# A change to a kernel

A Trainium2 kernel in raw Bass. Each change is traced through the code before it is run; then its result is given, and at the end why.

## The inputs

From the reference program:

~~~python
D_MODEL = 1024
BATCH = 1
SEQ = 256
DEPTH = 1
PLE_DIM = 256
MIX_WIDTH = D_MODEL
GDN_WIDTH = MIX_WIDTH // 2
HGRN_WIDTH = MIX_WIDTH - GDN_WIDTH
HEAD_DIM = 128
GDN_HEADS = GDN_WIDTH // HEAD_DIM
HGRN_HEADS = HGRN_WIDTH // HEAD_DIM
CONV_WIDTH = 4
GDN_CHUNK = 64
HGRN_CHUNK = 16
D_FF = 4 * D_MODEL
EPS = 1e-6
OFF_GDN_QKV = 0
OFF_GDN_Z = OFF_GDN_QKV + 3 * GDN_WIDTH
OFF_GDN_A = OFF_GDN_Z + GDN_WIDTH
OFF_GDN_B = OFF_GDN_A + GDN_HEADS
OFF_HG_F = OFF_GDN_B + GDN_HEADS
OFF_HG_I = OFF_HG_F + HGRN_WIDTH
OFF_HG_Q = OFF_HG_I + HGRN_WIDTH
OFF_HG_G = OFF_HG_Q + HGRN_WIDTH
IN_COLS = OFF_HG_G + HGRN_WIDTH
N_META = 16
D_MIX = D_MODEL
D_SC = D_MIX // 2
D_CF = D_MIX - D_SC
N_GROUPS_SC = 8
N_GROUPS_CF = 8
SC_WIDTH = 3
CF_WIDTH = 31
D_IN = 3 * D_SC + 2 * D_CF
PEER_HEADS = 8
PEER_N_KEYS = 128
PEER_N_EXPERTS = PEER_N_KEYS * PEER_N_KEYS
PEER_D_KEY = 256
PEER_D_HALF = PEER_D_KEY // 2
PEER_TOPK = 16
PEER_CHUNK = 256
_drawn_inputs = setup_inputs
def setup_inputs(seed=0):
    out = dict(first_inputs(seed))
    for name, value in second_inputs(seed + 1).items():
        if name != "x":
            out[name + "_2"] = value
    return out
def setup_inputs(seed=0):
    import zlib
    import numpy as np
    out = dict(_drawn_inputs(seed))
    spreads = {}
    factors = {'gdn_a_log': 3.465,
     'gdn_dt_bias': 7.044,
     'gdn_norm': 3.982,
     'hgrn_norm': 3.323,
     'post_mix_norm': 2.894,
     'pre_mlp_norm': 3.158,
     'post_mlp_norm': 9.367,
     'ple_norm': 17.365,
     'norm_mix_g_2': 3.244,
     'cf_conv_b_2': 10.276,
     'cf_ln_g_2': 26.144,
     'cf_ln_b_2': 25.012,
     'out_norm_g_sc_2': 29.18,
     'out_norm_g_cf_2': 25.795,
     'norm_ffn_g_2': 19.804,
     'final_norm_g_2': 8.018}
    for name, (base, spread) in spreads.items():
        noise = np.random.default_rng([zlib.crc32(name.encode()), seed]).standard_normal(out[name].shape)
        drawn = base * np.exp(spread * noise) if base else spread * noise
        out[name] = __import__('jax').numpy.asarray(drawn.astype(out[name].dtype))
    for name, factor in factors.items():
        out[name] = (out[name] * factor).astype(out[name].dtype)
    return out
~~~

## The kernel

This version passes the check below. Parts that the changes do not touch are left out, as marked.

~~~python
from contextlib import ExitStack
import concourse.bass as bass
from concourse import mybir
F32 = mybir.dt.float32
U32 = mybir.dt.uint32
F32R = mybir.dt.float32r
BF16 = mybir.dt.bfloat16
ALU = mybir.AluOpType
ACT = mybir.ActivationFunctionType
AX_X = mybir.AxisListType.X
P = 128
D = 1024
T = 256
NT = T // P
KD = D // P
HALF = 512
NH = 4
NC = NH * NT
META = 16
FF = 4096
EPS = 1e-6
SC_TAPS, CF_TAPS, GDN_TAPS = 3, 31, 4
# ... lines 23 to 30 left out
S = 2
# ... lines 32 to 38 left out
G_QKV = TILES_FQ
# ... lines 40 to 45 left out
G_GATE = G_PLE + 2
G_IN2 = G_GATE + 8
G_OUT2 = G_IN2 + 20
G_WQ = G_OUT2 + 8
# ... lines 50 to 53 left out
PEER_BODY = 4
G_V = G_PEER + N_KEYS
ROUTED = 56
U_EXP = 44
# ... lines 58 to 63 stand in the diff
_at = 0
for _name, _n in (("pre_mix", 8), ("head_norm", 2), ("pre_mlp", 8), ("mix2", 8), ("ffn2", 8),
                  ("gdn_conv", 12 * GDN_TAPS), ("sc_conv", 4 * SC_TAPS), ("cf_conv", 4 * CF_TAPS),
                  ("cf_b", 4), ("ln_g", 4), ("ln_b", 4), ("on_sc", 4), ("on_cf", 4)):
    COLS[_name] = _at
    _at += _n
NCOLS = _at
C_IDENT, C_ONES, C_TRI, C_LAST = 0, 128, 256, 384
# ... lines 72 to 77 left out
C_NEGHALF = C_IOTA16 + 16
C_EPS = C_NEGHALF + 16
NCONST = C_EPS + 1
def two_stack_kernel(nc, x_in, pT_in, consts_in, cols_in, rows_in, small_in, wab_in, meta_in,
                     stream_in, out):
    ctx = ExitStack()
    with ctx:
        def sb(name, shape, dt=F32):
            return ctx.enter_context(nc.sbuf_tensor(name, shape, dt))
        def sem(name):
            return ctx.enter_context(nc.semaphore(name))
# ... lines 89 to 98 left out
        cols = sb("cols", [P, NCOLS])
# ... lines 100 to 106 left out
        bank = [ctx.enter_context(nc.psum_tensor(f"bank{b}", [P, HALF], F32)) for b in range(8)]
        taken = [0]
        def area(*shape):
            n = 1
            for s in shape:
                n *= s
            a = arena[:, taken[0]:taken[0] + n]
            taken[0] += n
            assert taken[0] <= ARENA, taken[0]
            if len(shape) == 2:
                return a.rearrange("p (a b) -> p a b", a=shape[0])
            if len(shape) == 3:
                return a.rearrange("p (a b c) -> p a b c", a=shape[0], b=shape[1])
            if len(shape) == 4:
                return a.rearrange("p (a b c d) -> p a b c d", a=shape[0], b=shape[1], c=shape[2])
            return a
# ... lines 123 to 162 left out
        for l in range(1, LEVELS):
            at = sum(NC * P >> n for n in range(1, l))
            totals.append(tot[:, at:at + (NC * P >> l)])
# ... lines 166 to 169 left out
        state = arena[:, hg + 2 * D:hg + 2 * D + HALF]
        qs = arena[:, hg + 2 * D + HALF:hg + 3 * D]
# ... lines 172 to 178 left out
        pT = area(2, T)
        pT_hi, pT_lo = split_area("pT", 2, T)
        gsig = area(NT, D)
        hn_meta = area(D)
# ... lines 183 to 198 stand in the diff
        u_free = 84
        taken[0] = max(taken[0], u_free * T)
        scores = area(NT * NHH, N_KEYS)
        scores2 = area(N_KEYS)
# ... lines 203 to 215 left out
        ident = consts[:, C_IDENT:C_IDENT + P]
        ones = consts[:, C_ONES:C_ONES + P]
        iota = consts[:, C_IOTA:C_IOTA + P]
        iota16 = consts[:, C_IOTA16:C_IOTA16 + TOPK]
        neghalf = consts[:, C_NEGHALF:C_NEGHALF + 16]
        eps_col = consts[:, C_EPS:C_EPS + 1]
# ... lines 222 to 249 left out
        def col(name, i):
            return cols[:, COLS[name] + i:COLS[name] + i + 1]
# ... lines 252 to 266 left out
        logs = sb("logs", [P, 32])
        lnk, lnb, gplus, gbeta = (logs[:, 8 * n:8 * n + 8] for n in range(4))
        mstat = sb("mstat", [P, 96])
# ... lines 270 to 273 left out
        rqs = mstat[:, 64:72]
        ssq = [mstat[:, 72:76], mstat[:, 76:80]]
        ms = [mstat[:, 80:82], mstat[:, 82:84]]
# ... lines 277 to 282 stand in the diff
        hi_used = sem("hi_used")
        tiles_done = sem("tiles_done")
        front_in = sem("front_in")
# ... lines 286 to 290 left out
        act_step, dve_step, pool_step = sem("act_step"), sem("dve_step"), sem("pool_step")
# ... lines 292 to 295 left out
        tr_hi, tr_lo = sem("tr_hi"), sem("tr_lo")
# ... lines 297 to 320 left out
        scaled_out, gsig_out = sem("scaled_out"), sem("gsig_out")
        meta_sq, meta_rstd, meta_n, meta_full, meta_out, meta_in_hT = (
            sem("meta_sq"), sem("meta_rstd"), sem("meta_n"), sem("meta_full"), sem("meta_out"), sem("meta_in_hT"))
# ... lines 324 to 331 stand in the diff
            sem("pk_full"), sem("pk_out"), sem("hot1_ready"), sem("hot2_ready"), sem("g_full"), sem("w_out"))
        gel_out, wgt_out, peer_full = sem("gel_out"), sem("wgt_out"), sem("peer_full")
        hot1_eq, late_out = sem("hot1_eq"), sem("late_out")
# ... lines 335 to 341 stand in the diff
            for s in range(R):
                sp_eng.dma_start(ring[:, s, :], stream_in[s]).then_inc(slot_full[s], 16)
            with sp_eng.Fori(1, G_END // R) as i:
                for s in range(R):
                    sp_eng.wait_ge(lo_done, i * R + (s - R + 1))
                    sp_eng.dma_start(ring[:, s, :], stream_in[bass.ds(i * R + s, 1), :, :].rearrange("a p n -> p (a n)"))\
                          .then_inc(slot_full[s], 16)
            for s in range(PAD):
                sp_eng.wait_ge(lo_done, G_END + s - R + 1)
# ... lines 351 to 355 left out
        def _(pe):
            def tile(g):
                pe.wait_ge(hi_done, g + 1)
                return g % S, g + 1
            def product(o, a, b, first, last):
                nc.tensor.matmul(o, a[0], b[0], start=first, stop=False)
                nc.tensor.matmul(o, a[0], b[1], start=False, stop=False)
                return nc.tensor.matmul(o, a[1], b[0], start=False, stop=last)
# ... lines 364 to 367 left out
            def hT_block(n, k):
                pe.wait_ge(tr_lo, KD * n + k + 1)
            def transposes(n):
                src = transposed[n]
# ... lines 372 to 381 left out
            def passes(w, outs, stage_wait=None):
                slot, low = w
                for low_part in (False, True):
                    if low_part:
                        mm.then_inc(hi_used, 1)
                        pe.wait_ge(lo_done, low)
                    for o, x, part, tile_is_lhs, first, last in outs:
                        for xp in ((x[0],) if low_part else x):
                            wp = (w_lo if low_part else w_hi)[:, slot, part]
                            a, b = (wp, xp) if tile_is_lhs else (xp, wp)
                            if stage_wait is not None and not low_part and xp is x[0]:
# ... lines 393 to 395 left out
                mm.then_inc(tiles_done, 1)
                return mm
            def out_block(w, o, cols_of, stage=None):
                blocks = iter(range(KD))
# ... lines 400 to 402 left out
            def row_tile(w, lhs_of, b0, first, last):
                passes(w, [(bank[b0 + 2 * t + c][:, :], lhs_of(t), slice(c * HALF, (c + 1) * HALF), False, first, last)
                           for t in range(NT) for c in range(2)])
            def rows_out(g0, n, lhs, b0=0, stage=None):
                for k in range(n):
                    w = tile(g0 + k)
                    if stage is not None:
                        hT_block(stage, k)
                    row_tile(w, lambda t: lhs(k, t), b0, k == 0, k == n - 1)
# ... lines 412 to 588 left out
            with pe.Fori(0, MLP_ROUNDS) as i:
# ... lines 590 to 594 left out
                for m in range(8):
# ... lines 596 to 598 left out
                    row_tile((s, i * 16 + (G_MLP + 8 + m + 1)),
# ... lines 600 to 603 left out
            rows_out(G_PLE, 2, lambda k, t: (pT_hi[:, k, t * P:(t + 1) * P], pT_lo[:, k, t * P:(t + 1) * P]), 4)
            transposes(3)
            pe.wait_ge(scaled_out, 12)
            rows_out(G_GATE, 8, hT_lhs, 4, stage=3)
            transposes(4)
            pe.wait_ge(meta_in_hT, 1)
            def taken_in2(j):
                if j < 8:
                    pe.wait_ge(gg_out if j % 2 == 0 else u_out, j // 2 + 1)
                else:
                    pe.wait_ge((cg_out, m_out, bg_out)[(j - 8) % 3], (j - 8) // 3 + 1)
            for m in range(20):
                w = tile(G_IN2 + m)
                if m >= 4:
# ... lines 618 to 639 stand in the diff
                if m >= 4:
                    pe.wait_ge(qT_out, m - 3)
                out_block(w, bank[4 + m % 4][:, 0:T], slice(0, T), 5 if m == 0 else None)
            pe.wait_ge(qT_out, NHH)
            for n in range(2):
                slot, low = tile(G_KEYS + n)
                pe.wait_ge(lo_done, low)
                for t in range(NT):
                    for q in range(8):
                        hh, kq = 8 * n + q, slice(q * P, (q + 1) * P)
                        o = bank[4 * t + hh // 4][:, (hh % 4) * P:(hh % 4 + 1) * P]
                        tt = slice(t * P, (t + 1) * P)
# ... lines 652 to 655 left out
                mm.then_inc(tiles_done, 1)
# ... lines 657 to 705 left out
        def _(act):
            steps = [0]
            def link(ins):
                ins.then_inc(act_step, 1)
                steps[0] += 1
                act.wait_ge(act_step, steps[0])
# ... lines 712 to 719 left out
            def his(g0, n):
                for g in range(g0, g0 + n):
                    hi(g + S)
            def halves(buf):
                return [buf[:, t, c * HALF:(c + 1) * HALF] for t in range(NT) for c in range(2)]
            def blocks_out(n):
                for k in range(KD):
                    if k % 2 == 0:
                        act.wait_ge(tr_full, 4 * n + k // 2 + 1)
                    src = bank[k // 2][:, (k % 2) * T:(k % 2 + 1) * T]
# ... lines 730 to 755 left out
            for m in range(8):
                hi(m + S)
                act.wait_ge(tiles_done, m + 1)
                src = bank[4 + m % 4][:, 0:T]
# ... lines 760 to 767 left out
            for m in range(12):
# ... lines 769 to 771 left out
                nc.scalar.activation(conv[:, m, :], bank[4 + (G_QKV + m) % 4][:, 0:T], ACT.Copy,
                                     scale=cols[:, w + 3:w + 4]).then_inc(tap_out, 1)
# ... lines 774 to 811 left out
            for hd in range(NH):
                ins = nc.scalar.activation(tailc[:, hd:hd + 1], bank[1][:, 40 + 2 * hd:41 + 2 * hd], ACT.Exp,
                                           bias=cc(nadj, 2 * hd))
# ... lines 815 to 823 left out
            nc.scalar.activation(attX.rearrange("p h n -> p (h n)"), bank[0][:, :], ACT.Copy).then_inc(attx_out, 1)
# ... lines 825 to 828 left out
            act.wait_ge(tiles_done, G_Z + 4)
# ... lines 830 to 836 left out
            act.wait_ge(tiles_done, G_G + 4)
# ... lines 838 to 841 left out
            for hd in range(NH):
                ins = nc.scalar.activation(ktail[:, hd, :], bank[2][:, hd * P:(hd + 1) * P], ACT.Copy,
                                           scale=cc(tailc, hd))
            ins.then_inc(kt_out, 1)
            for l in range(1, LEVELS):
                for b in range(2):
                    act.wait_ge(t_full, 2 * (l - 1) + b + 1)
                    nc.scalar.activation(quad(tsb, b), bank4(b), ACT.Copy).then_inc(t_out, 1)
                if l <= NT:
                    act.wait_ge(ob_full, 1)
                    nc.scalar.activation(osb[:, l - 1, NH:8, :], bank4(5 + l), ACT.Copy).then_inc(ob_out, 1)
            act.wait_ge(st_full, 1)
            nc.scalar.activation(state, bank[2][:, :], ACT.Copy).then_inc(st_out, 1)
# ... lines 855 to 862 left out
            act.wait_ge(tiles_done, G_OUT + 8)
# ... lines 864 to 867 left out
            with act.Fori(0, MLP_ROUNDS) as i:
                for m in range(8):
                    hi(G_MLP + m + S, i, 16)
                    act.wait_ge(tiles_done, i * 16 + (G_MLP + m + 1))
# ... lines 872 to 876 left out
            nc.scalar.activation(pT_hi[:, :, :], pT, ACT.Copy).then_inc(pT_high, 1)
            his(G_PLE, 2)
            act.wait_ge(mlp_full, 1)
            squares(3, [bank[q][:, :] for q in range(4)])
            act.wait_ge(tiles_done, G_PLE + 2)
            squares(4, [bank[4 + q][:, :] for q in range(4)])
            blocks_out(3)
            his(G_GATE, 8)
            act.wait_ge(tiles_done, G_GATE + 8)
            for t in range(NT):
                for c in range(2):
                    nc.scalar.activation(gsig[:, t, c * HALF:(c + 1) * HALF], bank[4 + 2 * t + c][:, :], ACT.Sigmoid)\
# ... lines 889 to 937 stand in the diff
                his(G_WQ + m, 1)
                act.wait_ge(tiles_done, G_WQ + m + 1)
                nc.scalar.activation(qT_hi[:, m, :], bank[4 + m % 4][:, 0:T], ACT.Copy).then_inc(qT_high, 1)
            his(G_KEYS, 2)
            act.wait_ge(tiles_done, G_KEYS + 2)
            for b in range(8):
                nc.scalar.activation(scores[:, 4 * b:4 * b + 4, :], bank4(b), ACT.Copy)\
                    .then_inc(sc_out, 1)
            def gelu_rounds(first, last):
                with act.Fori(first, last) as i:
                    for j in range(PEER_BODY):
                        g = G_PEER + j
                        hi(g + S, i, PEER_BODY)
                        act.wait_ge(tiles_done, i * PEER_BODY + (g + 1))
# ... lines 952 to 958 left out
            def gelu_split(e, gated):
                hi(G_PEER + e + S)
                act.wait_ge(tiles_done, G_PEER + e + 1)
                src = bank[4 + e % 4]
# ... lines 963 to 969 left out
            def gate_rows(s):
                act.wait_ge(hot1_eq, s + 1)
                for n in range(4):
                    ins = nc.scalar.activation(hot1[:, s % 2, n, :], hot1[:, s % 2, n, :], ACT.Copy,
                                               scale=idxT[:, 2, 4 * s + n:4 * s + n + 1])
# ... lines 975 to 982 left out
            def wgt_high(j, at):
                nc.scalar.activation(wgt_hi[:, j % 2, :], act_all[:, at, :], ACT.Copy).then_inc(wgt_step, 1)
# ... lines 985 to 988 left out
            with act.Fori(0, N_KEYS // PEER_BODY - 1) as i:
                for j in range(PEER_BODY):
                    hi(G_V + j + S, i, PEER_BODY)
                    act.wait_ge(tiles_done, i * PEER_BODY + (G_V + j + 1))
                    nc.scalar.activation(wgt_hi[:, j % 2, :],
                                         act_all[:, bass.ds(i * PEER_BODY + (j + 2), 1), :].rearrange("p a t -> p (a t)"),
                                         ACT.Copy).then_inc(wgt_step, 1)
            for n in range(N_KEYS - PEER_BODY, N_KEYS):
                hi(G_V + n + S)
                if n + 2 < N_KEYS:
                    act.wait_ge(tiles_done, G_V + n + 1)
# ... lines 1000 to 1005 left out
        def _(pool):
            steps = [0]
            def link(ins):
                ins.then_inc(pool_step, 1)
                steps[0] += 1
                pool.wait_ge(pool_step, steps[0])
            def inv_rms(n):
# ... lines 1013 to 1016 left out
                nc.gpsimd.tensor_tensor(rstd[n % 2], ms[n % 2], neghalf[:, 0:NT], ALU.pow).then_inc(rstd_done, 1)
# ... lines 1018 to 1020 left out
            link(nc.gpsimd.tensor_scalar(mss[0:META, 1:2], mss[0:META, 0:1], 1.0 / D, EPS, ALU.mult, ALU.add))
            nc.gpsimd.tensor_tensor(mss[0:META, 2:3], mss[0:META, 1:2], neghalf[0:META, 0:1], ALU.pow)\
# ... lines 1023 to 1030 left out
            nc.gpsimd.tensor_tensor(rqk, rqk, neghalf, ALU.pow).then_inc(rqk_done, 1)
# ... lines 1032 to 1037 left out
                nc.gpsimd.tensor_tensor(levels[l % 2], lmat, over(consts[:, C_MASK + l * P:C_MASK + (l + 1) * P], NC),
                                        ALU.mult).then_inc(lvl_ready, 1)
            pool.wait_ge(hsum_done, 1)
            link(nc.gpsimd.tensor_scalar(hsum, hsum, 1.0 / P, EPS, ALU.mult, ALU.add))
# ... lines 1042 to 1053 stand in the diff
                pool.wait_ge(tiles_done, round_ * PEER_BODY + (g - S + 1))
                nc.gpsimd.tensor_tensor(w_lo[:, g % S, :], ring[:, g % R, :], w_hi[:, g % S, :].bitcast(F32),
                                        ALU.subtract).then_inc(lo_done, 1)
            pool.wait_ge(lo_done, G_PEER + S)
# ... lines 1058 to 1064 left out
        def _(dve):
            steps = [0]
            def link(ins):
                ins.then_inc(dve_step, 1)
                steps[0] += 1
                dve.wait_ge(dve_step, steps[0])
# ... lines 1071 to 1075 left out
            def blocks_out(n):
                for k in range(KD):
                    if k % 2 == 0:
                        dve.wait_ge(tr_hi, KD * n + k + 2)
                    src = bank[k // 2][:, (k % 2) * T:(k % 2 + 1) * T]
                    o = slice(hT_at[n], hT_at[n] + T)
                    nc.vector.scalar_tensor_tensor(hT_lo[:, k, o], src, block_scale(n, k), hT_hi[:, k, o].bitcast(F32),
                                                   ALU.mult, ALU.subtract).then_inc(tr_lo, 1)
            def lo(g, round_=0, per=0):
                dve.wait_ge(hi_done, round_ * per + (g + 1))
                if g >= S:
                    dve.wait_ge(tiles_done, round_ * per + (g - S + 1))
                nc.vector.tensor_tensor(w_lo[:, g % S, :], ring[:, g % R, :], w_hi[:, g % S, :].bitcast(F32),
                                        ALU.subtract).then_inc(lo_done, 1)
            def los(g0, n):
                for g in range(g0, g0 + n):
                    lo(g + S)
# ... lines 1093 to 1101 left out
            def add_rows(src):
                for t in range(NT):
                    nc.vector.tensor_tensor(h[:, t, :], h[:, t, :], src[:, t, :], ALU.add).then_inc(added, 1)
# ... lines 1105 to 1122 left out
            for m in range(12):
                lo(G_QKV + m + S)
                dve.wait_ge(tiles_done, G_QKV + m + 1)
                src = bank[4 + (G_QKV + m) % 4][:, 0:T]
# ... lines 1127 to 1237 left out
            for b in range(2):
                nc.vector.tensor_tensor(quad(yinv, b), over(ident, 4), bank4(b), ALU.subtract).then_inc(xy_ready, 1)
# ... lines 1240 to 1249 left out
            for l in range(1, LEVELS):
                s = 1 << l
                for b in range(2):
# ... lines 1253 to 1256 left out
                    nc.vector.tensor_tensor(x, x, dx, ALU.subtract).then_inc(xy_ready, 1)
# ... lines 1258 to 1299 left out
            dve.sem_inc(mid_out, 2)
            with dve.Fori(0, MLP_ROUNDS) as i:
                for m in range(8):
# ... lines 1303 to 1309 left out
                    nc.vector.tensor_tensor(mid_lo[:, m, :], mid[:, m % 2, :], mid_hi[:, m, :].bitcast(F32),
                                            ALU.subtract).then_inc(mid_out, 1)
# ... lines 1312 to 1314 left out
            nc.vector.tensor_tensor(pT_lo[:, :, :], pT, pT_hi[:, :, :].bitcast(F32), ALU.subtract).then_inc(pT_split, 1)
            los(G_PLE, 2)
            scaled_rows(3, 0, 1, post)
            add_rows(post)
            for t in range(NT):
                dve.wait_ge(added, 3 + t)
                dve.sem_inc(normed_done, 1)
            scaled_rows(4, 4, 2, emb)
            blocks_out(3)
            los(G_GATE, 8)
# ... lines 1325 to 1328 left out
            dve.wait_ge(tiles_done, G_GATE + 8)
            link(nc.vector.tensor_copy(hT_hi[:, :, 0:META], metaT[:, :, :]))
            nc.vector.tensor_tensor(hT_lo[:, :, 0:META], metaT[:, :, :], hT_hi[:, :, 0:META].bitcast(F32), ALU.subtract)\
                .then_inc(meta_in_hT, 1)
            nc.vector.memset(upad[:, :, 0:14], 0.0)
# ... lines 1334 to 1411 stand in the diff
            blocks_out(5)
            for m in range(NHH):
                los(G_WQ + m, 1)
                dve.wait_ge(qT_high, m + 1)
                nc.vector.tensor_tensor(qT_lo[:, m, :], bank[4 + m % 4][:, 0:T], qT_hi[:, m, :].bitcast(F32),
                                        ALU.subtract).then_inc(qT_out, 1)
            los(G_KEYS, 2)
# ... lines 1419 to 1424 left out
            def row(buf, at):
                return buf[:, bass.ds(at, 1), :].rearrange("p a n -> p (a n)")
# ... lines 1427 to 1441 left out
            for t in range(NT):
                for j, (op, arg) in enumerate(((ALU.logical_shift_right, 4), (ALU.bitwise_and, 15))):
# ... lines 1444 to 1446 left out
                    key = idxf[:, t, :, :].rearrange("p (h two) k -> p h two k", two=2)[:, :, j, :]
# ... lines 1448 to 1465 left out
            dve.sem_inc(pk_out, 1)
# ... lines 1467 to 1494 left out
            dve.wait_ge(lo_done, G_V + S)
# ... lines 1496 to 1540 left out
def _layout(np, a):
# ... lines 1542 to 1554 left out
    for at, name in ((G_I, "i"), (G_Z, "z"), (G_G, "g")):
# ... lines 1556 to 1572 left out
    def taps(w):
        return w.reshape(w.shape[0], -1, P).transpose(2, 1, 0).reshape(P, -1)
    cols = np.concatenate([
# ... lines 1576 to 1606 left out
~~~

## The check

Each version is built for the chip and then run in the instruction-level simulator with its race detector on. The run must end, and the outputs must be finite and agree with the reference within bounds. A version can fail by a data race, a semaphore race, a deadlock, NaN or inf, wrong values, a read of memory that it has not written, or a refusal by the build. The simulator fills memory that was never written with NaN and refuses most reads of bytes that still belong to an earlier tile.

## Change 1, to the kernel above

~~~diff
--- before.py
+++ after.py
@@ -58,6 +58,8 @@
 GROUPS = T // 4
 PAIRED = ROUTED + 2
 TAIL = PAIRED + GROUPS
+SHARED = (17, 18)
+PROD = 4
 assert G_PEER % R == 0 and G_MLP % R == 0 and G_END % R == 0 and PEER_BODY % R == 0
 assert ROUTED % PEER_BODY == 0 and U_EXP % PEER_BODY == 0 and TAIL <= N_KEYS
 COLS = {}
@@ -183,16 +185,21 @@
         meta_raw = gsig[:, 0, :]
         meta_junk = gsig[:, 1, :]
         taken[0] = taken_shared
+        UPAD = META + T + 14
         sgate = area(2, META + T)
-        upad = area(NH, META + T + 14)
+        upad = area(2, UPAD)
+        u_bank = [bank[b][:, 0:UPAD] for b in range(NH)]
+        prod = area(PROD, T)
+        pacc = area(2, T)
+        SHARED_AT = (0, CF_TAPS - SHARED[0])
         cfacc = area(NH, T)
         cgs = area(2, META + T)
         mconv = area(2, T + 2)
         scacc = area(NH, T)
-        yT = area(KD, T)
         yT_hi, yT_lo = split_area("yT", KD, T)
         sq2 = area(NH, T)
-        rstd2 = area(2, T)
+        sq_sc = area(NH, T)
+        var_diag = area(NT, P)
         taken[0] = taken_shared
         qT_hi, qT_lo = split_area("qT", NHH, T)
         act_all = arena[:, :].rearrange("p (e t) -> p e t", t=T)
@@ -277,6 +284,8 @@
         rstd = [mstat[:, 84:86], mstat[:, 86:88]]
         mss = mstat[:, 88:92]
         zeros = sb("zeros", [P, P // 2])
+        rms2 = sb("rms2", [P, 12])
+        rms_sc, ms_cf, rms_cf, r_sc, rstd_cf, r_cf = (rms2[:, 2 * n:2 * n + 2] for n in range(6))
         slot_full = [sem(f"slot_full{s}") for s in range(R)]
         hi_done = sem("hi_done")
         lo_done = sem("lo_done")
@@ -324,8 +333,11 @@
         gg_out, u_out, cg_out, m_out, bg_out = sem("gg_out"), sem("u_out"), sem("cg_out"), sem("m_out"), sem("bg_out")
         cf_done, mean_full, cen_out, cen_sq, var_full, rs_act = (
             sem("cf_done"), sem("mean_full"), sem("cen_out"), sem("cen_sq"), sem("var_full"), sem("rs_act"))
-        ln_out, ln_silu, y_sq, y_full, yT_out, sc_done = (
-            sem("ln_out"), sem("ln_silu"), sem("y_sq"), sem("y_full"), sem("yT_out"), sem("sc_done"))
+        var_diag_done = sem("var_diag_done")
+        ln_out, ln_silu, y_sq, sc_sq = sem("ln_out"), sem("ln_silu"), sem("y_sq"), sem("sc_sq")
+        first_tap, prod_out, pool_tap, sc_full, cf_full, rms_out, rms_done, sc_added = (
+            sem("first_tap"), sem("prod_out"), sem("pool_tap"), sem("sc_full"), sem("cf_full"), sem("rms_out"),
+            sem("rms_done"), sem("sc_added"))
         qT_out, sc_out, gate_in, gate_exp, picked_done = (
             sem("qT_out"), sem("sc_out"), sem("gate_in"), sem("gate_exp"), sem("picked_done"))
         pk_full, pk_out, hot1_ready, hot2_ready, g_full, w_out = (
@@ -335,7 +347,6 @@
         wab_split, pT_high, pT_split = sem("wab_split"), sem("pT_high"), sem("pT_split")
         mid_step, wgt_step = sem("mid_step"), sem("wgt_step")
         yT_high, yT_ready, qT_high = sem("yT_high"), sem("yT_ready"), sem("qT_high")
-        Y_AT = [5, 6, 7, 8, 1, 2, 3, 4]
         block = ctx.enter_context(nc.Block())
         @block.sync
         def _(sp_eng):
@@ -618,22 +629,57 @@
                     taken_in2(m - 4)
                 else:
                     pe.wait_ge(gsig_out, 4)
-                off, width = (META, T) if m >= 8 and (m - 8) % 3 == 2 else (0, META + T)
+                off, width = (0, META + T) if m < 8 else (META, T) if (m - 8) % 3 == 2 else (META - 2, T + 2)
                 out_block(w, bank[4 + m % 4][:, 0:width], slice(off, off + width), 4 if m == 0 else None)
-            def column_sums(b, operand):
-                for k in range(NH):
-                    mm = nc.tensor.matmul(bank[b][:, 0:T], ones, operand[:, k, :], start=(k == 0), stop=(k == NH - 1))
+            def column_sums(o, operand, blocks):
+                for b in blocks:
+                    mm = nc.tensor.matmul(o, ones, operand[:, b, :], start=(b == 0), stop=(b == NH - 1))
                 return mm
+            def token_sums(o, operand):
+                for t in range(NT):
+                    for b in range(NH):
+                        mm = nc.tensor.matmul(o[:, t:t + 1], operand[:, b, t * P:(t + 1) * P], ones[:, 0:1],
+                                              start=(b == 0), stop=(b == NH - 1))
+                return mm
+            def out2_tile(k, b0):
+                w = tile(G_OUT2 + k)
+                row_tile(w, lambda t: (yT_hi[:, k, t * P:(t + 1) * P], yT_lo[:, k, t * P:(t + 1) * P]), b0,
+                         k % NH == 0, k % NH == NH - 1)
+            mean, rstd_row, var, sc_ssq = bank[0][:, 0:T], bank[0][:, T:2 * T], bank[1][:, NT:2 * NT], bank[1][:, 0:NT]
+            cf_ssq = bank[4][:, 0:NT]
+            for b in range(NH):
+                taken_in2(16 + b)
+            pe.wait_ge(cf_done, 2)
+            column_sums(mean, cfacc, (0, 1))
+            pe.wait_ge(yT_ready, 1)
+            out2_tile(0, 4)
             pe.wait_ge(cf_done, NH)
-            column_sums(0, cfacc).then_inc(mean_full, 1)
+            column_sums(mean, cfacc, (2, 3)).then_inc(mean_full, 1)
+            pe.wait_ge(yT_ready, 2)
+            out2_tile(1, 4)
+            pe.wait_ge(sc_sq, NH)
+            token_sums(sc_ssq, sq_sc).then_inc(sc_full, 1)
+            pe.wait_ge(yT_ready, 3)
+            out2_tile(2, 4)
             pe.wait_ge(cen_sq, NH)
-            column_sums(1, sq2).then_inc(var_full, 1)
+            pe.wait_ge(rms_out, 1)
+            token_sums(var, sq2).then_inc(var_full, 1)
+            pe.wait_ge(yT_ready, 4)
+            out2_tile(3, 4)
+            pe.wait_ge(var_diag_done, 1)
+            nc.tensor.matmul(rstd_row, ones, var_diag, start=True, stop=True).then_inc(rs_act, 1)
+            pe.wait_ge(ln_out, NH)
+            pe.wait_ge(yT_ready, 5)
+            out2_tile(4, 0)
+            pe.wait_ge(yT_ready, 6)
+            out2_tile(5, 0)
+            pe.wait_ge(yT_ready, 7)
+            out2_tile(6, 0)
             pe.wait_ge(y_sq, NH)
-            column_sums(2, sq2).then_inc(y_full, 1)
-            pe.wait_ge(y_sq, 2 * NH)
-            column_sums(3, sq2).then_inc(y_full, 1)
+            pe.wait_ge(sc_added, 1)
+            token_sums(cf_ssq, sq2).then_inc(cf_full, 1)
             pe.wait_ge(yT_ready, KD)
-            rows_out(G_OUT2, 8, lambda k, t: (yT_hi[:, k, t * P:(t + 1) * P], yT_lo[:, k, t * P:(t + 1) * P]), 4)
+            out2_tile(7, 0)
             transposes(5)
             for m in range(NHH):
                 w = tile(G_WQ + m)
@@ -889,49 +935,74 @@
                         .then_inc(gsig_out, 1)
             squares(5, halves(h), 6)
             blocks_out(4)
-            for b in range(NH):
-                his(G_IN2 + 2 * b, 1)
-                act.wait_ge(tiles_done, G_IN2 + 2 * b + 1)
-                if b >= 2:
-                    act.wait_ge(u_out, b - 1)
-                nc.scalar.activation(sgate[:, b % 2, :], bank[4 + (2 * b) % 4][:, 0:META + T], ACT.Sigmoid)\
-                    .then_inc(gg_out, 1)
-                his(G_IN2 + 2 * b + 1, 1)
+            def product(b, k):
+                n = products[0]
+                if n >= PROD:
+                    act.wait_ge(pool_tap, n - PROD + 1)
+                nc.scalar.activation(prod[:, n % PROD, :], upad[:, b, k:k + T], ACT.Copy,
+                                     scale=col("cf_conv", b * CF_TAPS + k)).then_inc(prod_out, 1)
+                products[0] += 1
+            products = [0]
+            for m in range(8):
+                b = m // 2
+                his(G_IN2 + m, 1)
+                if m % 2 == 0:
+                    act.wait_ge(tiles_done, G_IN2 + m + 1)
+                    if b >= 2:
+                        act.wait_ge(u_out, b - 1)
+                    nc.scalar.activation(sgate[:, b % 2, :], bank[4 + m % 4][:, 0:META + T], ACT.Sigmoid).then_inc(gg_out, 1)
+                    if b:
+                        act.wait_ge(u_out, b)
+                        nc.scalar.activation(cfacc[:, b - 1, :], u_bank[b - 1][:, 0:T], ACT.Identity,
+                                             scale=col("cf_conv", (b - 1) * CF_TAPS), bias=col("cf_b", b - 1))\
+                            .then_inc(first_tap, 1)
+                if 2 <= m < 6:
+                    for k in range(SHARED[0] + 4 * (m - 2), min(SHARED[0] + 4 * (m - 1), CF_TAPS)):
+                        product(0, k)
+                if m >= 6:
+                    for k in range(SHARED[1] + 4 * (m - 6), SHARED[1] + 4 * (m - 5)):
+                        product(1, k)
+            act.wait_ge(u_out, NH)
+            nc.scalar.activation(cfacc[:, 3, :], u_bank[3][:, 0:T], ACT.Identity,
+                                 scale=col("cf_conv", 3 * CF_TAPS), bias=col("cf_b", 3)).then_inc(first_tap, 1)
+            def gained(k, acc, gain):
+                nc.scalar.activation(yT_hi[:, k, :], acc[:, k % NH, :], ACT.Copy, scale=col(gain, k % NH))\
+                    .then_inc(yT_high, 1)
             for b in range(NH):
                 m = 8 + 3 * b
                 his(G_IN2 + m, 1)
                 act.wait_ge(tiles_done, G_IN2 + m + 1)
                 if b >= 2:
                     act.wait_ge(m_out, b - 1)
-                nc.scalar.activation(cgs[:, b % 2, :], bank[4 + m % 4][:, 0:META + T], ACT.Copy).then_inc(cg_out, 1)
-                his(G_IN2 + m + 1, 2)
+                nc.scalar.activation(cgs[:, b % 2, 0:T + 2], bank[4 + m % 4][:, 0:T + 2], ACT.Copy).then_inc(cg_out, 1)
+                his(G_IN2 + m + 1, 1)
+                if b == 0:
+                    for k in range(SHARED[1] + 8, CF_TAPS):
+                        product(1, k)
+                if b:
+                    act.wait_ge(bg_out, b)
+                    gained(b - 1, scacc, "on_sc")
+                    nc.scalar.activation(sq_sc[:, b - 1, :], scacc[:, b - 1, :], ACT.Square).then_inc(sc_sq, 1)
+                his(G_IN2 + m + 2, 1)
+            act.wait_ge(bg_out, NH)
+            gained(3, scacc, "on_sc")
+            nc.scalar.activation(sq_sc[:, 3, :], scacc[:, 3, :], ACT.Square).then_inc(sc_sq, 1)
+            his(G_OUT2, 1)
             for b in range(NH):
                 act.wait_ge(cen_out, b + 1)
                 nc.scalar.activation(sq2[:, b, :], cfacc[:, b, :], ACT.Square).then_inc(cen_sq, 1)
-            act.wait_ge(var_full, 1)
-            nc.scalar.activation(rstd2[:, 0, :], bank[1][:, 0:T], ACT.Sqrt, scale=1.0 / HALF, bias=eps_col)\
-                .then_inc(rs_act, 1)
+            his(G_OUT2 + 1, 2)
+            his(G_OUT2 + 3, 1)
             for b in range(NH):
                 act.wait_ge(ln_out, b + 1)
                 nc.scalar.activation(cfacc[:, b, :], cfacc[:, b, :], ACT.Silu, scale=col("ln_g", b),
                                      bias=col("ln_b", b)).then_inc(ln_silu, 1)
-            act.wait_ge(ln_silu, NH)
+            for b in range(NH):
+                act.wait_ge(ln_silu, b + 1)
+                gained(NH + b, cfacc, "on_cf")
             for b in range(NH):
                 nc.scalar.activation(sq2[:, b, :], cfacc[:, b, :], ACT.Square).then_inc(y_sq, 1)
-            act.wait_ge(y_full, 1)
-            act.wait_ge(sc_done, NH)
-            for b in range(NH):
-                nc.scalar.activation(sq2[:, b, :], scacc[:, b, :], ACT.Square).then_inc(y_sq, 1)
-            nc.scalar.activation(rstd2[:, 1, :], bank[2][:, 0:T], ACT.Sqrt, scale=1.0 / HALF, bias=eps_col)\
-                .then_inc(rs_act, 1)
-            act.wait_ge(y_full, 2)
-            act.wait_ge(ln_out, NH)
-            nc.scalar.activation(rstd2[:, 0, :], bank[3][:, 0:T], ACT.Sqrt, scale=1.0 / HALF, bias=eps_col)\
-                .then_inc(rs_act, 1)
-            for k in (4, 5, 6, 7, 0, 1, 2, 3):
-                act.wait_ge(yT_out, Y_AT[k])
-                nc.scalar.activation(yT_hi[:, k, :], yT[:, k, :], ACT.Copy).then_inc(yT_high, 1)
-            his(G_OUT2, 8)
+            his(G_OUT2 + 4, 4)
             squares(6, halves(h), 8)
             blocks_out(5)
             for m in range(NHH):
@@ -1042,12 +1113,34 @@
             nc.gpsimd.tensor_tensor(hr, hsum, neghalf, ALU.pow).then_inc(hr_done, 1)
             for n in range(1, 6):
                 inv_rms(n)
-            pool.wait_ge(lo_done, G_IN2 + 8 + S)
-            for g in range(G_IN2 + 8 + S, G_OUT2 + S):
+            taps = [0]
+            def pool_taps(b, n):
+                for _ in range(n):
+                    at = taps[0]
+                    first = at == SHARED_AT[b]
+                    pool.wait_ge(prod_out, at + 1)
+                    if first:
+                        nc.gpsimd.tensor_copy(pacc[:, b, :], prod[:, at % PROD, :]).then_inc(pool_tap, 1)
+                    else:
+                        pool.wait_ge(pool_tap, at)
+                        nc.gpsimd.tensor_tensor(pacc[:, b, :], pacc[:, b, :], prod[:, at % PROD, :], ALU.add)\
+                            .then_inc(pool_tap, 1)
+                    taps[0] += 1
+            def split(g):
+                pool.wait_ge(lo_done, g)
                 pool.wait_ge(hi_done, g + 1)
                 pool.wait_ge(tiles_done, g - S + 1)
                 nc.gpsimd.tensor_tensor(w_lo[:, g % S, :], ring[:, g % R, :], w_hi[:, g % S, :].bitcast(F32),
                                         ALU.subtract).then_inc(lo_done, 1)
+            pool_taps(0, CF_TAPS - SHARED[0])
+            pool_taps(1, 8)
+            split(G_IN2 + 8 + S)
+            pool_taps(1, CF_TAPS - SHARED[1] - 8)
+            for g in range(G_IN2 + 9 + S, G_OUT2 + S):
+                split(g)
+            for n, rms, r in ((1, rms_sc, r_sc), (2, ms_cf, rstd_cf), (3, rms_cf, r_cf)):
+                pool.wait_ge(rms_out, n)
+                nc.gpsimd.tensor_tensor(r, rms, neghalf[:, 0:NT], ALU.pow).then_inc(rms_done, 1)
             inv_rms(6)
             def lo_at(g, round_=0):
                 pool.wait_ge(hi_done, round_ * PEER_BODY + (g + 1))
@@ -1334,78 +1427,149 @@
             dve.wait_ge(added, 6)
             normalise(5, 4)
             blocks_out(4)
+            dve.wait_ge(tr_lo, KD * 5)
             for b in range(NH):
+                nc.vector.memset(u_bank[b][:, 0:14], 0.0)
+            def gate_block(b):
                 m = 2 * b + 1
-                los(G_IN2 + m - 1, 2)
+                src = bank[4 + m % 4][:, 0:META + T]
                 dve.wait_ge(tiles_done, G_IN2 + m + 1)
                 dve.wait_ge(gg_out, b + 1)
-                nc.vector.tensor_tensor(upad[:, b, 14:14 + META + T], bank[4 + m % 4][:, 0:META + T], sgate[:, b % 2, :],
-                                        ALU.mult).then_inc(u_out, 1)
-                dve.wait_ge(u_out, b + 1)
-            def cf_taps(b, first, last):
-                w = COLS["cf_conv"] + b * CF_TAPS
-                for k in range(first, last):
-                    tap = cols[:, w + k:w + k + 1]
-                    if k == 0:
-                        link(nc.vector.tensor_scalar(cfacc[:, b, :], upad[:, b, 0:T], tap, col("cf_b", b),
-                                                     ALU.mult, ALU.add))
-                        continue
-                    ins = nc.vector.scalar_tensor_tensor(cfacc[:, b, :], upad[:, b, k:k + T], tap,
-                                                         cfacc[:, b, :], ALU.mult, ALU.add)
-                    if k < CF_TAPS - 1:
-                        link(ins)
-                    else:
-                        ins.then_inc(cf_done, 1)
+                if b < 2:
+                    nc.vector.tensor_tensor(upad[:, b, 14:UPAD], src, sgate[:, b % 2, :], ALU.mult)
+                nc.vector.tensor_tensor(u_bank[b][:, 14:UPAD], src, sgate[:, b % 2, :], ALU.mult).then_inc(u_out, 1)
+            ends = [SHARED[0], SHARED[1], CF_TAPS, CF_TAPS]
+            next_tap = [1] * NH
+            tap_at = [None] * NH
+            last_block = [None]
+            def tap(b):
+                k = next_tap[b]
+                if k == 1:
+                    dve.wait_ge(first_tap, b + 1)
+                    dve.wait_ge(u_out, b + 1)
+                else:
+                    dve.wait_ge(dve_step, tap_at[b])
+                ins = nc.vector.scalar_tensor_tensor(cfacc[:, b, :], u_bank[b][:, k:k + T],
+                                                     col("cf_conv", b * CF_TAPS + k), cfacc[:, b, :], ALU.mult, ALU.add)
+                next_tap[b] += 1
+                if next_tap[b] == CF_TAPS:
+                    ins.then_inc(cf_done, 1)
+                else:
+                    ins.then_inc(dve_step, 1)
+                    steps[0] += 1
+                    tap_at[b] = steps[0]
+            def taps(n, blocks):
+                for _ in range(n):
+                    open_ = [b for b in blocks if next_tap[b] < ends[b]]
+                    if not open_:
+                        return
+                    b = max(open_, key=lambda b: (b != last_block[0], ends[b] - next_tap[b]))
+                    tap(b)
+                    last_block[0] = b
+            def merge(b):
+                assert next_tap[b] == ends[b]
+                dve.wait_ge(dve_step, tap_at[b])
+                dve.wait_ge(pool_tap, SHARED_AT[b] + CF_TAPS - SHARED[b])
+                nc.vector.tensor_tensor(cfacc[:, b, :], cfacc[:, b, :], pacc[:, b, :], ALU.add).then_inc(cf_done, 1)
+            def low_part(k, acc, gain):
+                dve.wait_ge(yT_high, k + 1)
+                nc.vector.scalar_tensor_tensor(yT_lo[:, k, :], acc[:, k % NH, :], col(gain, k % NH),
+                                               yT_hi[:, k, :].bitcast(F32), ALU.mult, ALU.subtract).then_inc(yT_ready, 1)
+            los(G_IN2, 2)
+            gate_block(0)
+            los(G_IN2 + 2, 1)
+            taps(4, (0,))
+            los(G_IN2 + 3, 1)
+            gate_block(1)
+            taps(4, (0,))
+            los(G_IN2 + 4, 1)
+            taps(4, (0, 1))
+            los(G_IN2 + 5, 1)
+            gate_block(2)
+            taps(4, (0, 1))
+            los(G_IN2 + 6, 1)
+            taps(4, (0, 1, 2))
+            los(G_IN2 + 7, 1)
+            gate_block(3)
             for b in range(NH):
                 m = 8 + 3 * b
-                cf_taps(b, 0, 10)
+                taps(6, range(NH))
                 dve.wait_ge(tiles_done, G_IN2 + m + 2)
                 dve.wait_ge(cg_out, b + 1)
-                lead = META - 2
-                nc.vector.tensor_tensor(mconv[:, b % 2, :], bank[4 + (m + 1) % 4][:, lead:META + T],
-                                        cgs[:, b % 2, lead:META + T], ALU.mult).then_inc(m_out, 1)
-                cf_taps(b, 10, 20)
+                nc.vector.tensor_tensor(mconv[:, b % 2, :], bank[4 + (m + 1) % 4][:, 0:T + 2], cgs[:, b % 2, 0:T + 2],
+                                        ALU.mult).then_inc(m_out, 1)
+                taps(3, range(NH))
+                w = COLS["sc_conv"] + b * SC_TAPS
                 dve.wait_ge(m_out, b + 1)
-                w = COLS["sc_conv"] + b * SC_TAPS
-                link(nc.vector.tensor_scalar(scacc[:, b, :], mconv[:, b % 2, 0:T], cols[:, w:w + 1], None, ALU.mult))
+                nc.vector.tensor_scalar(scacc[:, b, :], mconv[:, b % 2, 0:T], cols[:, w:w + 1], None, ALU.mult)\
+                    .then_inc(dve_step, 1)
+                steps[0] += 1
                 for k in range(1, SC_TAPS):
-                    link(nc.vector.scalar_tensor_tensor(scacc[:, b, :], mconv[:, b % 2, k:k + T],
-                                                        cols[:, w + k:w + k + 1], scacc[:, b, :], ALU.mult, ALU.add))
+                    done = steps[0]
+                    taps(2, range(NH))
+                    dve.wait_ge(dve_step, done)
+                    nc.vector.scalar_tensor_tensor(scacc[:, b, :], mconv[:, b % 2, k:k + T], cols[:, w + k:w + k + 1],
+                                                   scacc[:, b, :], ALU.mult, ALU.add).then_inc(dve_step, 1)
+                    steps[0] += 1
+                done = steps[0]
+                if b:
+                    low_part(b - 1, scacc, "on_sc")
+                taps(3, range(NH))
+                dve.wait_ge(dve_step, done)
                 dve.wait_ge(tiles_done, G_IN2 + m + 3)
                 nc.vector.tensor_tensor(scacc[:, b, :], scacc[:, b, :], bank[4 + (m + 2) % 4][:, 0:T], ALU.mult)\
                     .then_inc(bg_out, 1)
-                cf_taps(b, 20, CF_TAPS)
-            dve.wait_ge(cf_done, NH)
+                if b == 1:
+                    taps(2 * (ends[0] - next_tap[0]), (0, 3))
+                    merge(0)
+                if b == 2:
+                    taps(2 * (ends[1] - next_tap[1]), (1, 2))
+                    merge(1)
+            taps(2 * CF_TAPS, range(NH))
+            low_part(3, scacc, "on_sc")
+            dve.wait_ge(lo_done, G_OUT2 + S)
+            los(G_OUT2, 1)
             dve.wait_ge(mean_full, 1)
             for b in range(NH):
                 nc.vector.scalar_tensor_tensor(cfacc[:, b, :], bank[0][:, 0:T], -1.0 / HALF, cfacc[:, b, :],
                                                ALU.mult, ALU.add).then_inc(cen_out, 1)
+            los(G_OUT2 + 1, 1)
+            dve.wait_ge(sc_full, 1)
+            nc.vector.tensor_scalar(rms_sc, bank[1][:, 0:NT], 1.0 / HALF, EPS, ALU.mult, ALU.add).then_inc(rms_out, 1)
+            los(G_OUT2 + 2, 1)
+            dve.wait_ge(var_full, 1)
+            nc.vector.tensor_scalar(ms_cf, bank[1][:, NT:2 * NT], 1.0 / HALF, EPS, ALU.mult, ALU.add).then_inc(rms_out, 1)
+            dve.wait_ge(rms_done, 2)
+            for t in range(NT):
+                ins = nc.vector.tensor_scalar(var_diag[:, t, :], ident, rstd_cf[:, t:t + 1], None, ALU.mult)
+            ins.then_inc(var_diag_done, 1)
+            los(G_OUT2 + 3, 1)
             dve.wait_ge(rs_act, 1)
-            link(nc.vector.reciprocal(rstd2[:, 0, :], rstd2[:, 0, :]))
             dve.wait_ge(cen_out, NH)
-            dve.wait_ge(cen_sq, NH)
             for b in range(NH):
-                nc.vector.tensor_tensor(cfacc[:, b, :], cfacc[:, b, :], rstd2[:, 0, :], ALU.mult).then_inc(ln_out, 1)
-            dve.wait_ge(bg_out, NH)
-            dve.sem_inc(sc_done, NH)
-            for j, (acc, gain, at) in enumerate(((cfacc, "on_cf", 4), (scacc, "on_sc", 0))):
-                r = rstd2[:, 1 - j, :]
-                dve.wait_ge(rs_act, 2 + j)
-                link(nc.vector.reciprocal(r, r))
-                for b in range(NH):
-                    nc.vector.scalar_tensor_tensor(yT[:, at + b, :], acc[:, b, :], col(gain, b), r, ALU.mult, ALU.mult)\
-                        .then_inc(yT_out, 1)
-                for b in range(NH):
-                    dve.wait_ge(yT_high, NH * j + b + 1)
-                    nc.vector.tensor_tensor(yT_lo[:, at + b, :], yT[:, at + b, :], yT_hi[:, at + b, :].bitcast(F32),
-                                            ALU.subtract).then_inc(yT_ready, 1)
-            dve.wait_ge(lo_done, G_OUT2 + S)
-            los(G_OUT2, 8)
+                nc.vector.tensor_tensor(cfacc[:, b, :], cfacc[:, b, :], bank[0][:, T:2 * T], ALU.mult).then_inc(ln_out, 1)
+            for b in range(NH):
+                low_part(NH + b, cfacc, "on_cf")
+            def add_part(r, b0):
+                for t in range(NT):
+                    for c in range(2):
+                        o = slice(c * HALF, (c + 1) * HALF)
+                        ins = nc.vector.scalar_tensor_tensor(h[:, t, o], bank[b0 + 2 * t + c][:, :], r[:, t:t + 1],
+                                                             h[:, t, o], ALU.mult, ALU.add)
+                    yield ins
+            dve.wait_ge(rms_done, 1)
+            dve.wait_ge(tiles_done, G_OUT2 + NH)
+            for ins in add_part(r_sc, 4):
+                pass
+            ins.then_inc(sc_added, 1)
+            los(G_OUT2 + 4, 3)
+            dve.wait_ge(cf_full, 1)
+            nc.vector.tensor_scalar(rms_cf, bank[4][:, 0:NT], 1.0 / HALF, EPS, ALU.mult, ALU.add).then_inc(rms_out, 1)
+            los(G_OUT2 + 7, 1)
             dve.wait_ge(tiles_done, G_OUT2 + 8)
-            for t in range(NT):
-                for c in range(2):
-                    o = slice(c * HALF, (c + 1) * HALF)
-                    ins = nc.vector.tensor_tensor(h[:, t, o], h[:, t, o], bank[4 + 2 * t + c][:, :], ALU.add)
+            dve.wait_ge(rms_done, 3)
+            dve.wait_ge(sc_added, 1)
+            for ins in add_part(r_cf, 0):
                 ins.then_inc(added, 1)
             dve.wait_ge(added, 8)
             normalise(6, 5)
~~~

### Trace

1. Hunks in order.
 - Constants SHARED, PROD.
 - Arena: upad 4→2 blocks, `u_bank` on banks 0-3, prod, pacc, sq_sc, var_diag; yT and rstd2 go.
 - SBUF `rms2`; ten semaphores in, `y_full`, `yT_out`, `sc_done` out; Y_AT gone.
 - PE: conv widths, sums in banks 0, 1, 4, OUT2 halves in banks 4-7 then 0-3.
 - ACT: first tap, products, `gained`.
 - Pool: tap sums, `split`, three pow.
 - DVE: interleaved taps, merges, low parts, normalisation after the projection.

2. Space. Arena in floats: upad −572, prod +1024, pacc +512, yT −2048, rstd2 −512, sq_sc +1024, var_diag +256. The net is −316, so the arena assert is no tighter here. `rms2` adds 48 bytes a partition.

3. Do the bank 0-3 memsets hit unread transposes? DVE does `dve.wait_ge(tr_lo, KD * 5)` after blocks_out(4), whose own waits on `tr_hi` cover ACT's reads. PE next writes banks 4-7. A u row is 286 floats, within 512. Columns 0:14 are memset and 14:286 written by gate_block before u_out. Closed.

4. Widths. Non-bg tiles now cover hT columns 14..271, 258 wide; cgs takes 0:T+2 and mconv is T+2. The old slice `lead:META + T` with lead 14 selected the same columns. Bg tiles keep META,T.

5. ACT against DVE, first trips. DVE `gate_block(0)` needs tiles_done G_IN2+2 and gg_out 1. ACT at m=2 waits u_out 1, writes first tap 0, then products k=17..20. DVE tap(0) waits first_tap 1. At m=4 ACT waits u_out 2; DVE reaches gate_block(1) after four taps of block 0, needing gg_out 2 from m=2. At m=6 u_out 3 comes from gate_block(2), needing gg_out 3 from m=4. Last, ACT waits u_out 4 and gate_block(3) needs gg_out 4 from m=6. No cycle. ACT reads bank b only before DVE's taps on b are released, so no bank is shared at once.

6. Products: block 0 has 17..30, 14 of them; block 1 has 18..21, 22..25, 26..30, 13 of them. Pool takes 14, 8, 5, with firsts at 0 and 14. Product n≥4 waits pool_tap n−3, the add that read that slot. Pool's `split(G_IN2 + 8 + S)` after 22 taps needs the hi from his(G_IN2+8), which ACT issues before products 22..26, and tiles_done G_IN2+9, whose low part DVE made. The other five taps precede split G_IN2+11; ACT's products need only pool_tap. Closed. Merges wait 14 and 27: right.

7. Does cf_done 2 really mean blocks 0 and 1? Remaining taps start 16,17,30,30. After the eight on block 0 they are 8,17,30,30; after two rounds of (0,1), 4,13,30,30; after (0,1,2), 4,11,28,30. Trip b=0 issues 16 taps, alternating 3 and 2: 4,11,20,22. Trip b=1: 4,11,12,14, then eight on (0,3): 0,11,12,10, and merge(0) asserts true. Trip b=2 gives 0,5,6,6; ten on (1,2) give 0,0,1,6, and merge(1) follows. Blocks 2 and 3 are both unfinished, so cf_done 1 and 2 are exactly the merges. PE may then overwrite bank 0; no later tap reads u_bank[0].

8. Tap dependencies. Each tap waits `tap_at[b]`, its block's previous step; first taps wait first_tap and u_out. The scacc chain saves `done` before interleaved taps and waits for it. Both address the same-engine stale-read hazard that the Trainium skill's VectorE page describes. Each DVE instruction has at most one PSUM tensor input, and PSUM outputs are fp32.

9. IN2 banks before OUT2: taken_in2(16..19) waits bg_out 3, cg_out 4, m_out 4, bg_out 4. Banks 4-7 are free.

10. PSUM groups. Mean starts at b=0, stays open over out2_tile(0,4) in banks 4-7, and ends at b=3; nothing else starts in bank 0 meanwhile. In bank 1 each token column ends before the next start; the PSUM page says `first_mm` clears bits, not data, so earlier columns survive. var waits rms_out 1, DVE's read of sc_ssq. rstd_row in bank 0 waits var_diag_done, issued after the centring reads. out2_tile(4,0) waits ln_out 4, after the last read of banks 0 and 1. cf_ssq in bank 4 waits sc_added.

11. Is removed `dve.wait_ge(cen_sq, NH)` missed when cfacc is rescaled? DVE waits rs_act 1, and PE passed cen_sq 4 before that matmul. The same chain protects sq2 until ACT reuses it. Closed.

12. OUT2 progress. lo(G_OUT2+2) needs tiles_done +1; tile 0 needs cf_done 2 and yT_ready 1, both earlier. lo(+3) needs hi(+3), issued after four cen_sq, fed by centring already issued. Tile 2 follows sc_full, needing sc_sq 4. Tile 3 follows var_full. DVE waits rms_done 2 and then signals var_diag_done, which PE needs. lo(+6),(+7),(+8) need tiles 4..6, which need yT_ready 5..7 from low parts already issued. Tile 6's low part is the first of those three. Tile 7 follows cf_full, and lo(+7) is made already. No cycle. lo_done changes hands at G_IN2+8+S and G_OUT2+S, each with a wait.

13. Values. Pulling the token's rms through the projection is exact in algebra: token sums land on the token's partition, sc blocks use r_sc in banks 4-7, cf blocks r_cf in banks 0-3. `ones` times var_diag gives rstd by column on all partitions. Adding EPS then pow −0.5 matches sqrt plus reciprocal. Low parts subtract yT_hi from acc times the same gain. yT_high runs 0..7 and each low part waits k+1.

14. `var_diag` enters the matmul as [P,2,128] against a [P,256] output: counts agree and it is contiguous. The builder's shape rule is not printed; the element step fits the hardware. `added` gains two, to 8. transposes(5), whose waits are not all printed, takes normalise(6,5) output, produced after the bank 0-3 reads.

15. No fault was found. The riskiest access is PE's early mean sum over bank 0 while taps run; merge(1) being the second cf_done, with 0,0,1,6 remaining, closes it. Residual risk is the 3-D operand and unseen arena overlaps. The forecast is a pass.

Verdict before the run: it passes the check (chance of passing: 82 in 100).

### Result

The version passed the check.

## Why change 1 passed

A near version deadlocked:

~~~text
DeadlockException: Deadlock detected!
simulate(): machine quiescent with 18 timeline(s) still parked — deadlock:
  core 0 I-11114: parked on SemWait { wait: SyncWait { sync_type: semaphore, id: 105, ant_name: Some("lo_done"), wait_mode: sem_ge_reg, wait_value: None, wait_reg: Some("SP_tmp_73") }, receive_overhead_ns: 0 }
  core 0 I-2334: parked on SemWait { wait: SyncWait { sync_type: semaphore, id: 104, ant_name: Some("hi_done"), wait_mode: sem_ge_imm, wait_value: Some(125), wait_reg: None }, receive_overhead_ns: 12 }
[cut]
~~~

From that version to this one (the hunks that bear on the fault; 9 others are left out):

~~~diff
--- before.py
+++ after.py
@@ -962,6 +966,4 @@
             nc.scalar.activation(cfacc[:, 3, :], u_bank[3][:, 0:T], ACT.Identity,
                                  scale=col("cf_conv", 3 * CF_TAPS), bias=col("cf_b", 3)).then_inc(first_tap, 1)
-            for k in range(SHARED[1] + 8, CF_TAPS):
-                product(1, k)
             def gained(k, acc, gain):
                 nc.scalar.activation(yT_hi[:, k, :], acc[:, k % NH, :], ACT.Copy, scale=col(gain, k % NH))\
@@ -975,4 +977,7 @@
                 nc.scalar.activation(cgs[:, b % 2, 0:T + 2], bank[4 + m % 4][:, 0:T + 2], ACT.Copy).then_inc(cg_out, 1)
                 his(G_IN2 + m + 1, 1)
+                if b == 0:
+                    for k in range(SHARED[1] + 8, CF_TAPS):
+                        product(1, k)
                 if b:
                     act.wait_ge(bg_out, b)
~~~

The tightest place is the four-slot product buffer between ACT and Pool. `product` waits `act.wait_ge(pool_tap, n - PROD + 1)`. The last product is n=26, so it waits for pool_tap 23. Pool has made 22 taps before `split(G_IN2 + 8 + S)`, and its 23rd comes only after that split, which waits `pool.wait_ge(hi_done, g + 1)`. ACT makes that high part in `his(G_IN2 + m, 1)` with m=8.

The passing version puts the `product(1, k)` loop under `if b == 0:`, after `his(G_IN2 + m, 1)` and `his(G_IN2 + m + 1, 1)`, so Pool can pass the split.

In the near version the same five products stood before both calls. ACT waits for pool_tap 23, and Pool waits for the high part that ACT has not issued. The message shows a wait on hi_done 125. With G_IN2 = 114, a value that rests partly on left-out lines, 125 equals G_IN2+8+S+1. The parked instruction is likely Pool's split, or PE's tile G_IN2+10, which waits for the same value. The lo_done wait through `SP_tmp_73` is the sync engine's ring refill, held up downstream. The rule is in the code: a bounded buffer's producer must not wait on a consumer that needs the producer's later work.

On a chip. No chip run of this version is shown, and a pass in the simulator leaves that open.

The trace in hindsight. The forecast was right. Step 6 decided it: it placed his(G_IN2+8) before products 22..26 and closed the cycle that the near version has. Step 4 is false in "Non-bg tiles now cover hT columns 14..271, 258 wide": for m < 8 the slice is (0, META + T), columns 0..271, 272 wide; only the non-bg tiles from m = 8 on are 258 wide. Step 15 ranked the mean sum as riskiest, while the near run shows the product placement was. The pass settles step 14's doubt on the `var_diag` operand for the build and simulator, and the arena doubt for this run. Step 14 rests on left-out waits for transposes(5).

To carry over. When work is shared through a small ring of slots between in-order engines, count the consumer's steps before its next foreign wait, and check that the producer issues what meets that wait before a product that needs a later slot release.
